# A change to a kernel

A Trainium2 kernel in raw Bass. Each change is traced through the code before it is run; then its result is given, and at the end why.

## The inputs

From the reference program:

~~~python
D_MODEL = 1024
BATCH = 1
SEQ = 256
DEPTH = 2
DEC_BATCH = 8
DEC_SEQ = 8
PAST_LEN = 2048
PAGE_SIZE = 128
N_MIXERS = 2
N_LAYERS_A = (DEPTH + 1) // 2
N_LAYERS_B = DEPTH // 2
A_HEADS = 8
A_KEY = 128
A_VAL = D_MODEL // A_HEADS
B_HEADS = 4
B_KEY = D_MODEL // 2 // B_HEADS
B_VAL = D_MODEL // B_HEADS
B_GATE_RANK = 16
B_GATE_NORMALIZER = 16.0
CHUNK = 16
MEM_LEN = 256
X_HEADS = 4
X_HEAD_DIM = D_MODEL // X_HEADS
N_EXPERTS = 16
N_GROUPS = 4
EXPERTS_PER_GROUP = N_EXPERTS // N_GROUPS
TOP_K = 2
D_EXPERT = 512
DN_ALPHA = (2 * DEPTH) ** 0.25
DN_BETA = (8 * DEPTH) ** -0.25
LN_EPS = 1e-5
RMS_EPS = 1e-6
A_IN = 2 * A_HEADS * A_KEY + A_HEADS * A_VAL + D_MODEL
B_IN = 2 * B_HEADS * B_KEY + B_HEADS * B_VAL + D_MODEL + B_GATE_RANK
kernel_name = "hgrn2_gla_memxattn_grouped_moe_step"
F32 = jnp.float32
_drawn_inputs = setup_inputs
def setup_inputs(seed: int = 0) -> dict:
    key = jax.random.key(seed)
    ks = iter(jax.random.split(key, 32))
    def nrm(shape, scale):
        return jax.random.normal(next(ks), shape, F32) * scale
    D = D_MODEL
    return {
        "x_prompt": nrm((BATCH, SEQ, D), 1.0),
        "x_sample": nrm((DEC_BATCH, DEC_SEQ, D), 1.0),
        "state_hgrn": nrm((N_LAYERS_A, DEC_BATCH, A_HEADS, A_KEY, A_VAL), 0.5),
        "state_gla": nrm((N_LAYERS_B, DEC_BATCH, B_HEADS, B_KEY, B_VAL), 1.0),
        "cache_mem_k": nrm((DEPTH, DEC_BATCH, MEM_LEN, X_HEADS, X_HEAD_DIM), 1.0),
        "cache_mem_v": nrm((DEPTH, DEC_BATCH, MEM_LEN, X_HEADS, X_HEAD_DIM), 1.0),
        "mem_prompt": nrm((BATCH, MEM_LEN, D), 1.0),
        "hgrn_w_in": nrm((N_LAYERS_A, D, A_IN), D ** -0.5),
        "hgrn_lb_logits": nrm((DEPTH + 1, A_HEADS * A_KEY), 0.1),
        "hgrn_norm_g": 1.0 + nrm((N_LAYERS_A, A_VAL), 0.02),
        "hgrn_w_out": nrm((N_LAYERS_A, A_HEADS * A_VAL, D), DN_BETA * (A_HEADS * A_VAL) ** -0.5),
        "gla_w_in": nrm((N_LAYERS_B, D, B_IN), D ** -0.5),
        "gla_w_gk2": nrm((N_LAYERS_B, B_GATE_RANK, B_HEADS * B_KEY), B_GATE_RANK ** -0.5),
        "gla_b_gk2": nrm((N_LAYERS_B, B_HEADS * B_KEY), 0.02),
        "gla_norm_g": 1.0 + nrm((N_LAYERS_B, B_VAL), 0.02),
        "gla_w_out": nrm((N_LAYERS_B, B_HEADS * B_VAL, D), DN_BETA * (B_HEADS * B_VAL) ** -0.5),
        "xattn_w_q": nrm((DEPTH, D, D), D ** -0.5),
        "xattn_w_kv": nrm((DEPTH, D, 2 * D), D ** -0.5),
        "xattn_w_o": nrm((DEPTH, D, D), DN_BETA * D ** -0.5),
        "router_w": nrm((D, N_EXPERTS), D ** -0.5),
        "router_bias": nrm((N_EXPERTS,), 0.01),
        "moe_w_gate": nrm((DEPTH, N_EXPERTS, D, D_EXPERT), D ** -0.5),
        "moe_w_up": nrm((DEPTH, N_EXPERTS, D, D_EXPERT), D ** -0.5),
        "moe_w_down": nrm((DEPTH, N_EXPERTS, D_EXPERT, D), DN_BETA * D_EXPERT ** -0.5),
        "ln_g": 1.0 + nrm((DEPTH, 3, D), 0.02),
        "ln_b": nrm((DEPTH, 3, D), 0.02),
    }
def setup_inputs(seed=0):
    import zlib
    import numpy as np
    out = dict(_drawn_inputs(seed))
    spreads = {}
    factors = {'hgrn_norm_g': 3.232, 'gla_b_gk2': 6.455, 'gla_norm_g': 8.0}
    for name, (base, spread) in spreads.items():
        noise = np.random.default_rng([zlib.crc32(name.encode()), seed]).standard_normal(out[name].shape)
        drawn = base * np.exp(spread * noise) if base else spread * noise
        out[name] = __import__('jax').numpy.asarray(drawn.astype(out[name].dtype))
    for name, factor in factors.items():
        out[name] = (out[name] * factor).astype(out[name].dtype)
    return out
~~~

## The kernel

This version passes the check below. Parts that the changes do not touch are left out, as marked.

~~~python
from contextlib import ExitStack
import concourse.bass as bass
from concourse import mybir
F32 = mybir.dt.float32
F32R = mybir.dt.float32r
I32 = mybir.dt.int32
U32 = mybir.dt.uint32
ACT = mybir.ActivationFunctionType
ALU = mybir.AluOpType
AX_X = mybir.AxisListType.X
P = 128
D = 1024
KT = D // P
LAYERS = 2
PROMPT = 256
# ... lines 16 to 28 left out
NR, NH = 4, 3
NB = 512
GCH = 24
# ... lines 32 to 35 left out
MOE_ORDER = []
# ... lines 37 to 43 left out
MR, MH = 8, 4
# ... lines 45 to 52 left out
    for kind, count in kinds:
# ... lines 54 to 78 left out
def slot_of(k):
    return (k - CHUNKS0) % NR if k < CHUNKS0 else (k - CHUNKS1) % NR
def hi_slot(k):
    return k % NH if k < CHUNKS0 else (k - CHUNKS0) % NH
# ... lines 83 to 108 left out
def at(static, groups, per):
    return static if groups is None else groups * per + static
def decoder_step(nc, a):
    with ExitStack() as ctx:
        def sb(name, shape, dt=F32):
            return ctx.enter_context(nc.sbuf_tensor(name, shape, dt))
        def sem(name):
            return ctx.enter_context(nc.semaphore(name))
        with nc.sbuf_tensor("raw", [P, NR, 4, NB], F32) as raw:
            pass
        w_lo = sb("w_lo", [P, NR, 4, NB], F32R)
        with nc.sbuf_tensor("hi_raw", [P, NH, 4, NB], F32) as hi_raw:
# ... lines 121 to 123 left out
        xt_hi = sb("xt_hi", [P, KT, TILES * P], F32R)
        xt_lo = sb("xt_lo", [P, KT, TILES * P], F32R)
        ln_gb = sb("ln_gb", [P, 2, D])
        ident = sb("ident", [P, P])
        ones = sb("ones", [P, P])
        eps = sb("eps", [P, 1])
        before = sb("before", [P, P])
# ... lines 131 to 158 left out
        ps = ctx.enter_context(nc.psum_tensor("ps", [P, 8, 512], F32))
# ... lines 160 to 162 left out
        st_kv = stage("kv", {"mem": ([P, 2, D], F32), "out": ([P, 2, 2, NB], F32),
# ... lines 164 to 192 left out
        st_raw = stage("moe_in", {"raw": ([P, MR - NR, 4, NB], F32)})
        st_moe = stage("moe", {
            "lo": ([P, MR - NR, 4, NB], F32R), "hi": ([P, MH - NH, 4, NB], F32R),
# ... lines 196 to 206 left out
            "mc": ([P, 1], F32), "mc2": ([P, 1], F32)})
        loaded = [sem(f"w_loaded{i}") for i in range(MR)]
        w_high = sem("w_high")
        w_low = sem("w_low")
        w_used = sem("w_used")
        evac = [sem("evac0"), sem("evac1")]
        xt_ps, xt_h, xt_l, xt_pad = sem("xt_ps"), sem("xt_h"), sem("xt_l"), sem("xt_pad")
# ... lines 214 to 220 stand in the diff
        dve_step, act_step, pool_step = sem("dve_step"), sem("act_step"), sem("pool_step")
        y_out = sem("y_out")
        mx_sig, mx_fg, mx_ln, mx_scan = sem("mx_sig"), sem("mx_fg"), sem("mx_ln"), sem("mx_scan")
        mx_lr, mx_lrc, mx_z, mx_min = sem("mx_lr"), sem("mx_lrc"), sem("mx_z"), sem("mx_min")
        hd_t, hd_e, hd_tab, hd_kp, hd_qp = sem("hd_t"), sem("hd_e"), sem("hd_tab"), sem("hd_kp"), sem("hd_qp")
        hd_lev, hd_carry, hd_sc, hd_tr = sem("hd_lev"), sem("hd_carry"), sem("hd_sc"), sem("hd_tr")
        hd_sel, hd_kt, hd_u, hd_mid, hd_end = sem("hd_sel"), sem("hd_kt"), sem("hd_u"), sem("hd_mid"), sem("hd_end")
        hd_kh, hd_kl, hd_km, hd_vh, hd_vl = sem("hd_kh"), sem("hd_kl"), sem("hd_km"), sem("hd_vh"), sem("hd_vl")
        hd_in, hd_os, hd_sa = sem("hd_in"), sem("hd_os"), sem("hd_sa")
        hd_o, hd_us, hd_ss = sem("hd_o"), sem("hd_us"), sem("hd_ss")
        hd_sq, hd_og, hd_ms, hd_ln, hd_r = sem("hd_sq"), sem("hd_og"), sem("hd_ms"), sem("hd_ln"), sem("hd_r")
        hd_y, hd_hi, hd_fin = sem("hd_y"), sem("hd_hi"), sem("hd_fin")
        s0_in = [sem("s0_in0"), sem("s0_in1")]
        s0_out = [sem("s0_out0"), sem("s0_out1")]
        s_out = [sem("s_out0"), sem("s_out1")]
        at_z = sem("at_z")
        at_v = [sem(f"at_v{i}") for i in range(7)]
        at_tr, at_ka, at_kv = sem("at_tr"), sem("at_ka"), sem("at_kv")
        at_sc, at_max, at_exp, at_p = sem("at_sc"), sem("at_max"), sem("at_exp"), sem("at_p")
        at_vs, at_pt, at_pta, at_ptv, at_pv = sem("at_vs"), sem("at_pt"), sem("at_pta"), sem("at_ptv"), sem("at_pv")
        at_ona, at_onv, at_ot, at_oh, at_ol = sem("at_ona"), sem("at_onv"), sem("at_ot"), sem("at_oh"), sem("at_ol")
        rt_w, rt_c, rt_ps, rt_e, rt_g, rt_pos, rt_n, rt_comb = sem("rt_w"), sem("rt_c"), sem("rt_ps"), sem("rt_e"), sem("rt_g"), sem("rt_pos"), sem("rt_n"), sem("rt_comb")
        mo = [{k: sem(f"mo{l}_{k}") for k in (
# ... lines 244 to 246 left out
        def raw_at(r):
            return raw[:, r] if r < NR else st_raw["raw"][:, r - NR]
        def lo_at(r):
            return w_lo[:, r] if r < NR else st_moe["lo"][:, r - NR]
# ... lines 251 to 254 left out
        def hi_at(r):
            return w_hi[:, r] if r < NH else st_moe["hi"][:, r - NH]
        def high_low_values(l):
            return w_hi[:, hi_slot(in_end(l) + 1)].rearrange("p (f a) n -> p f (a n)", f=2)
        def high_low_keys(l):
            return w_hi[:, hi_slot(in_end(l) + 2), 2, 0:PROMPT].rearrange("p (f k) -> p f k", f=2)
# ... lines 261 to 268 left out
        def block_source(db):
            if db < KV_BLOCKS:
                return a["xattn_w_kv"][db // 4], (db % 4) * NB
            l = 0 if db < BLOCKS0 else 1
            n = db - first_block(l)
            if n < IN_BLOCKS[l]:
                kind, c = block_kind(l, n)
                if l == 0:
                    return a["hgrn_w_in"][0], {"q": 0, "f": 1024, "v": 2048, "gate": 3072}[kind] + c * NB
                return a["gla_w_in"][0], {"q": 0, "k": 512, "v": 1024, "gate": 2048}[kind] + c * NB
            n -= IN_BLOCKS[l]
            w = (a["hgrn_w_out" if l == 0 else "gla_w_out"][0], a["xattn_w_q"][l], a["xattn_w_o"][l])[n // 2]
            return w, (n % 2) * NB
        @block.sync
        def _(sp):
            def load(k, groups, src, dst=None):
                l = 0 if k < CHUNKS0 else 1
                n = k - NR - keys_no(l)
                if k >= CHUNKS0 and k - CHUNKS0 < NR:
                    sp.wait_ge(w_used, at(CHUNKS0 - 7 + slot_of(k), groups, GCH))
                elif 0 <= n < BATCHES:
                    sp.wait_ge(at_tr, 4 * (BATCHES * l + n + 1))
                elif k >= NR:
                    sp.wait_ge(w_used, at(k - NR + 1, groups, GCH))
                sp.dma_start(raw[:, slot_of(k)] if dst is None else dst, src).then_inc(loaded[slot_of(k)], 16)
            def memory(l, kind, n):
                if n == 0:
                    for par in range(2):
                        sp.wait_ge(kv_out[par], 16 * KV_BLOCKS // 2)
                src = a["mem_k_prompt" if kind == "k" else "mem_v_prompt"][l, 0] if n == 0 else a["cache_mem_" + kind][l, n - 1]
                return src.rearrange("(p t) (u h) d -> p t u (h d)", p=P, u=2)
            def values(l, n):
                sp.dma_start(value_at(n).rearrange("p (t u) c -> p t u c", u=2), memory(l, "v", n)).then_inc(at_v[n if n < NH else n - 2], 16)
            def dense(first, last, groups):
                for k in range(first, last):
                    l = 0 if k < CHUNKS0 else 1
                    n = k - keys_no(l)
                    if 0 <= n < KV_CHUNKS:
                        kind, n = ("k", n) if n < BATCHES else ("v", n - BATCHES + NH)
                        load(k, groups, memory(l, kind, n), raw[:, slot_of(k)].rearrange("p (t u) c -> p t u c", u=2))
# ... lines 309 to 313 left out
                        elif (kind, n) == ("v", 4):
                            sp.wait_ge(at_sc, 3 * l + 2)
                            values(l, 5)
                    else:
                        k2 = k - l * KV_CHUNKS - (KV_CHUNKS if n >= KV_CHUNKS else 0)
                        w, col = block_source(k2 // 2)
                        load(k, groups, chunk_of(w, col, k2 % 2))
                        if n == KV_CHUNKS + 1:
                            sp.wait_ge(at_sc, 3 * l + 3)
                            for n in range(6, BATCHES):
                                values(l, n)
            def group(l, base, groups, g, first):
                order = [4, 5, 6, 7, 0, 1, 2, 3] + list(range(MR, GCH)) if first else range(GCH)
                for j in order:
                    what, e, half = MOE_ORDER[j]
# ... lines 329 to 331 left out
                        w = w[expert]
                    else:
                        w = w[bass.ds(expert, 1)].rearrange("a r c -> (a r) c")
                    src = down_rows(w, half) if what == "down" else up_rows(w, half)
                    if first and NR <= j < MR:
                        sp.wait_ge(at_ol, 4 * (l + 1))
                    elif first and j < NR:
                        sp.wait_ge(w_used, at(base - NR + j + 1, groups, GCH))
# ... lines 340 to 347 stand in the diff
            sp.dma_start(x[0:64, 2, :], a["x_sample"].rearrange("b t c -> (b t) c")).then_inc(x_in, 16)
            groups = None
            done = 3
            for l in range(LAYERS):
                H, V, VB, _ = mixer_shape(l)
                m = st_mix[l]
                s_in = a["state_hgrn" if l == 0 else "state_gla"][0]
                s_new = a["state_hgrn_sample" if l == 0 else "state_gla_sample"][0]
                s_fin = a["state_hgrn_prompt" if l == 0 else "state_gla_prompt"][0, 0]
                def state_in(h):
                    n = 8 * l + h
                    if h >= 2:
                        sp.wait_ge(s0_out[n % 2], 16 * (n // 2))
                    sp.dma_start(m["s0"][:, n % 2], s_in[:, h].rearrange("b k v -> k b v")).then_inc(s0_in[n % 2], 16)
                dense(done, in_end(l), groups)
                sp.wait_ge(mx_scan, 8 * l + H)
# ... lines 364 to 367 left out
                for h in range(H):
                    n = 8 * l + h
                    sp.wait_ge(hd_end, n + 1)
                    sp.dma_start(s_fin[h], m["st"][:, n % 2, V:2 * V]).then_inc(s_out[n % 2], 16)
                    sp.wait_ge(hd_ss, us_done(l, h + 1))
                    sp.dma_start(s_new[:, h].rearrange("b k v -> k b v"), m["s0"][:, n % 2]).then_inc(s0_out[n % 2], 16)
# ... lines 374 to 379 left out
                sp.wait_ge(rt_n, l + 1)
                nl = sp.value_load(n_last[0:1, 0:1], min_val=3, max_val=11)
                with sp.Fori(1, nl) as i:
# ... lines 383 to 385 left out
            for par in range(2):
                sp.wait_ge(s_out[par], 16 * 6)
                sp.wait_ge(s0_out[par], 16 * 6)
        @block.gpsimd
        def _(pool):
            steps = [0]
            def link(ins):
                steps[0] += 1
                ins.then_inc(pool_step, 1)
                pool.wait_ge(pool_step, steps[0])
            def select(t, fill, base, pattern, mult, op=ALU.is_ge):
                link(nc.gpsimd.affine_select(out=t, in_=t, compare_op=op, fill=fill, base=base,
                                             pattern=pattern, channel_multiplier=mult))
# ... lines 399 to 404 stand in the diff
                     (w_gk[:, :], a["gla_w_gk2"][0]),
                     (w_lr[:, :, :], a["gla_w_in"][0][:, 3072:3088].rearrange("(k p) n -> p k n", p=P)),
                     (router[:, :, :], a["router_w"].rearrange("(k p) n -> p k n", p=P)),
                     (r_bias[:, :], a["router_bias"].partition_broadcast(P))]
            small += [(lb_rows[:, r, :], a["hgrn_lb_logits"][r].rearrange("(h p) -> p h", p=P)) for r in range(3)]
            with nc.allow_non_contiguous_dma(reason="a few hundred words, once"):
                for dst, src in small:
                    pool.dma_start(dst, src).then_inc(consts_in, 16)
# ... lines 413 to 439 left out
            for c in range(4):
                rows = slice(32 * c, 32 * c + 32)
                link(nc.gpsimd.tensor_copy(mask4[rows, :], mask_f[rows, 4 * c:4 * c + 4]))
                link(nc.gpsimd.tensor_copy(own_rows[rows, 8 * c:8 * c + 8], ident[rows, 40 * c:40 * c + 8]))
            nc.gpsimd.sem_inc(consts, 1)
            for db in range(KV_BLOCKS):
# ... lines 446 to 448 left out
                pool.dma_start(dst[:, :, (c % 2) * NB:(c % 2 + 1) * NB], st_kv["out"][:, par]).then_inc(kv_out[par], 16)
# ... lines 450 to 517 left out
            def head_mask(l, h):
# ... lines 519 to 523 left out
                nc.gpsimd.tensor_tensor(masked_keys(l)[0:96], high_low_keys(l)[0:96].bitcast(F32).unsqueeze(2).to_broadcast([96, 2, 4, P]),
                                        mask4[0:96].unsqueeze(1).unsqueeze(3).to_broadcast([96, 2, 4, P]), ALU.mult).then_inc(hd_km, 1)
# ... lines 526 to 558 left out
        def _(act):
            splits = [0]
            def split(k, groups):
                r = slot_of(k)
                act.wait_ge(loaded[r], at(16 * loads_of(k), groups, 16 * GCH // MR))
# ... lines 564 to 566 left out
                if k >= CHUNKS0 and k - CHUNKS0 < NH:
                    act.wait_ge(w_used, at(CHUNKS0, groups, GCH))
                elif 0 <= k - keys_no(0 if k < CHUNKS0 else 1) - KV_CHUNKS < NH:
                    act.wait_ge(w_used, at(keys_no(0 if k < CHUNKS0 else 1) + BATCHES + 2, groups, GCH))
                elif k >= NH:
                    act.wait_ge(w_used, at(k - NH + 1, groups, GCH))
                nc.scalar.activation(hi_at(hi_slot(k)), raw_at(r), ACT.Copy).then_inc(w_high, 1)
            def split_expert(l, j, g, first):
                base = CHUNKS0 if l == 0 else CHUNKS1
                act.wait_ge(loaded[j % MR], at(16 * moe_loads_of(l, j), g, 16 * GCH // MR))
                act.wait_ge(w_used, at(base if first and j < MH else base + j - MH + 1, g, GCH))
                nc.scalar.activation(hi_at(j % MH), raw_at(j % MR), ACT.Copy).then_inc(w_high, 1)
# ... lines 579 to 582 left out
            def block_out(db, groups, out, ins, func, **kw):
                split_ahead(db, groups)
                act.wait_ge(w_used, at(chunk_no(db) + 2, groups, GCH))
                return nc.scalar.activation(out, ins, func, **kw)
            def transposed(u, tiles):
                for kt in range(KT):
                    act.wait_ge(xt_ps, 8 * u + kt + 1)
                    nc.scalar.activation(xt_hi[:, kt, 0:tiles * P], ps[:, kt % 4, 0:tiles * P], ACT.Copy).then_inc(xt_h, 1)
# ... lines 591 to 596 left out
            def turned(u, t):
                n = live(t)
                per = NB // n
                for half in range(KT // per):
                    act.wait_ge(xt_ps, turns(u, t) + half + 1)
                    nc.scalar.activation(xt_hi[:, per * half:per * (half + 1), t * P:t * P + n],
                                         ps[:, (0, 2, 7)[t] + half, :].rearrange("p (k s) -> p k s", s=n), ACT.Copy).then_inc(xt_h, 1)
            def layer_norm(q, u, moe=False):
                def rows_hi(t):
                    act.wait_ge(ln_done, TILES * q + t + 1)
                    nc.scalar.activation(st_moe["xn_hi"][:, t, :], x[:, t, :], ACT.Copy).then_inc(mo[q // 3]["xh"], 1)
# ... lines 608 to 632 left out
            def head_keys(l, h):
                m, n = st_mix[l], l * 8 + h
                act.wait_ge(hd_tr, n + 1)
                nc.scalar.activation(m["kt"][:, n % 2], ps[:, 2, 0:PROMPT], ACT.Copy).then_inc(hd_kt, 1)
                if h:
                    act.wait_ge(hd_km, n)
                nc.scalar.activation(high_low_keys(l)[0:96], ps[0:96, 2, PROMPT:2 * PROMPT].rearrange("p (f k) -> p f k", f=2), ACT.Copy).then_inc(hd_kh, 1)
            def head_rows(l, h):
                V, m, n = mixer_shape(l)[1], st_mix[l], l * 8 + h
                act.wait_ge(hd_in, n + 1)
                nc.scalar.activation(m["os"][:, 0], ps[:, 5, 0:2 * V], ACT.Copy).then_inc(hd_os, 1)
            def head_mid(l, h):
# ... lines 645 to 648 left out
                nc.scalar.activation(m["st"][:, n % 2, 0:V], ps[:, 3, 0:V], ACT.Copy).then_inc(hd_mid, 1)
# ... lines 650 to 657 left out
            def head_norm(l, h):
                H, V, VB, gs = mixer_shape(l)
                m, n = st_mix[l], l * 8 + h
                act.wait_ge(hd_ms, n + 1)
                if h:
                    act.wait_ge(hd_y, n)
                nc.scalar.activation(m["rn"][:], ps[:, 4, 0:NT], ACT.Ln, bias=eps[:, 0:1], scale=1.0 / V).then_inc(hd_ln, 1)
                act.wait_ge(hd_ln, n + 1)
                nc.scalar.activation(m["rn"][:], m["rn"][:], ACT.Exp, scale=-0.5).then_inc(hd_r, 1)
# ... lines 667 to 673 stand in the diff
                if db >= 2:
                    act.wait_ge(kv_out[par], 16 * (db // 2))
                block_out(db, None, st_kv["out"][:, par], ps[:, 4 * par:4 * par + 2, :], ACT.Copy).then_inc(evac[par], 1)
            transposed(1, TILES)
            act.wait_ge(consts_in, 160)
            nc.scalar.activation(lr_hi[:], w_lr[:], ACT.Copy)
            nc.scalar.activation(r_hi[:], router[:], ACT.Copy).then_inc(rt_w, 1)
            act.wait_ge(consts, 4)
            nc.scalar.activation(lb_rows[:], lb_rows[:], ACT.Exp).then_inc(consts, 1)
            groups = None
            for l in range(LAYERS):
# ... lines 685 to 689 left out
                if l == 1:
                    act.wait_ge(mx_lr, 1)
                    nc.scalar.activation(m["lr_t"][:], ps[0:16, 7, 0:NT], ACT.Copy).then_inc(mx_lrc, 1)
# ... lines 693 to 699 left out
                for nb in range(IN_BLOCKS[l]):
# ... lines 701 to 710 left out
                    elif kind == "v":
# ... lines 712 to 718 left out
                        nc.scalar.activation(m["v"][64:P, 2, c * NB:(c + 1) * NB], ps[0:64, 4 * par + 2, :], ACT.Copy).then_inc(v_high, 1)
# ... lines 720 to 747 left out
                for c in range(2):
# ... lines 749 to 751 left out
                    nc.scalar.activation(t_["qs"][:, 4 * c:4 * c + 4, :, 0:8], ps[:, b4:b4 + 4, PROMPT:NT].rearrange("p c (b i) -> p c b i", b=8),
                                         ACT.Copy).then_inc(evac[d2 % 2], 1)
                def keys_out(n):
                    for s in (0, 2):
# ... lines 756 to 758 left out
                        nc.scalar.activation(t_["kt"][:, n % KT_SLOTS, 2 * s:2 * s + 2, :], ps[:, key_bank(n, s), :].rearrange("p (b m) -> p b m", b=2),
                                             ACT.Copy).then_inc(at_ka, 1)
# ... lines 761 to 768 left out
                def prompt_pt(r):
                    act.wait_ge(at_pt, 8 * l + r + 1)
                    nc.scalar.activation(t_["pt"][:, r % 2, :, (r // 2) * P:(r // 2 + 1) * P],
                                         ps[:, (0, 1, 6, 7)[r], :].rearrange("p (h q) -> p h q", h=XH), ACT.Copy).then_inc(at_pta, 1)
                def samples_pt(r):
                    act.wait_ge(at_pt, 8 * l + 4 + 2 * r + 1)
                    nc.scalar.activation(t_["pts"][:, r, 0], ps[:, 6 - 2 * r, :].rearrange("p (h s) -> p h s", h=XH), ACT.Copy).then_inc(at_pta, 1)
                def rows_out(r):
                    if r == 0:
                        act.wait_ge(w_used, at(keys_no(l) + KV_CHUNKS, groups, GCH))
                    else:
                        act.wait_ge(at_vs, l + 1)
                    nc.scalar.activation(t_["rows"][:, r, 0:NB], ps[:, 6 - 2 * r, :], ACT.Copy).then_inc(at_ona, 1)
                def rows_back(r):
                    act.wait_ge(at_ot, 2 * l + r + 1)
                    nc.scalar.activation(xt_hi[:, :, PROMPT + 32 * r:PROMPT + 32 * r + 32].rearrange("p k (b i) -> p k b i", b=4),
                                         ps[:, 2 - 2 * r:4 - 2 * r, :].rearrange("p a (k b i) -> p (a k) b i", k=4, b=4)[:, :, :, 0:8],
                                         ACT.Copy).then_inc(at_oh, 1)
# ... lines 787 to 800 left out
                for c in range(2):
                    act.wait_ge(at_pv, 2 * l + c + 1)
                    nc.scalar.activation(xt_hi[:, 4 * c:4 * c + 4, 0:PROMPT], ps[:, 2 - 2 * c:4 - 2 * c, :].rearrange("p a (b q) -> p (a b) q", b=2),
                                         ACT.Copy).then_inc(at_oh, 1)
# ... lines 805 to 822 left out
                nc.scalar.activation(m["rt"][:], ps[0:EXPERTS, 4, 0:TILES * P], ACT.Copy).then_inc(rt_c, 1)
# ... lines 824 to 827 left out
                def side(i, what, n, k, bank_no=7):
# ... lines 829 to 832 left out
                    if what == "cw":
                        nc.scalar.activation(m["cw"][:], bank[:, 0:EPG], ACT.Copy).then_inc(s["read"], 1)
                    elif what == "pt":
                        nc.scalar.activation(m["pick_t"][:], bank[:, 0:TILES * P], ACT.Copy).then_inc(s["read"], 1)
                    elif what == "g":
                        nc.scalar.activation(m["xg"][:, n * NB:(n + 1) * NB], bank, ACT.Copy).then_inc(s["read"], 1)
                    else:
                        nc.scalar.activation(xt_hi[:, 4 * n:4 * n + 4, 0:P], bank.rearrange("p (k s) -> p k s", k=4), ACT.Copy).then_inc(s["xgh"], 1)
                def sums_out(g):
                    act.wait_ge(w_used, at(base, g, GCH))
                    nc.scalar.activation(m["y_hi"][:].rearrange("p (a c) -> p a c", a=2), ps[:, 4:6, :], ACT.Copy).then_inc(s["yh"], 1)
                def visit(i, first, last_one):
# ... lines 845 to 848 left out
                    for j in range(GCH):
                        for e in range(EPG):
                            if j == GU_LAST[e]:
                                act.wait_ge(w_used, at(base + j + 1, g, GCH))
                                act.wait_ge(s["h"], i * EPG + e + 1)
                                nc.scalar.activation(m["sil"][:], ps[:, 2 * (e % 2), :], ACT.Silu).then_inc(s["sil"], 1)
                        if j in T_AFTER:
                            e = T_AFTER[j]
                            act.wait_ge(s["t"], i * EPG + e + 1)
                            nc.scalar.activation(m["ht_hi"][:, e % 2], ps[:, 6, :].rearrange("p (k s) -> p k s", k=4), ACT.Copy).then_inc(s["hth"], 1)
# ... lines 859 to 861 left out
                        if first and 4 <= j < 4 + TILES:
                            act.wait_ge(s["xl"], TILES)
                            nc.scalar.activation(x[:, j - 4, :], x[:, j - 4, :], ACT.Copy, scale=ALPHA).then_inc(s["scaled"], 1)
# ... lines 865 to 884 left out
        def _(dve):
            splits, steps = [0], [0]
# ... lines 887 to 890 left out
            def split(k, groups):
                dve.wait_ge(w_high, at(k + 1, groups, GCH))
                nc.vector.tensor_tensor(lo_at(slot_of(k)), raw_at(slot_of(k)), hi_at(hi_slot(k)).bitcast(F32), ALU.subtract).then_inc(w_low, 1)
            def split_expert(k, j, g):
                dve.wait_ge(w_high, at(k + 1, g, GCH))
                nc.vector.tensor_tensor(lo_at(j % MR), raw_at(j % MR), hi_at(j % MH).bitcast(F32), ALU.subtract).then_inc(w_low, 1)
# ... lines 897 to 900 left out
            def block_done(db, groups):
                split_ahead(db, groups)
                dve.wait_ge(w_used, at(chunk_no(db) + 2, groups, GCH))
            def transposed(u, tiles):
                for kt in range(KT):
                    dve.wait_ge(xt_h, 8 * u + kt + 1)
                    nc.vector.tensor_tensor(xt_lo[:, kt, 0:tiles * P], ps[:, kt % 4, 0:tiles * P],
                                            xt_hi[:, kt, 0:tiles * P].bitcast(F32), ALU.subtract).then_inc(xt_l, 1)
# ... lines 909 to 917 left out
            def samples_pad(src):
                nc.vector.tensor_copy(xt_hi[:, :, NT:TILES * P], src).then_inc(xt_pad, 1)
# ... lines 920 to 922 left out
            def add_block(db, groups):
                split_ahead(db, groups)
                dve.wait_ge(w_used, at(chunk_no(db) + 2, groups, GCH))
# ... lines 926 to 933 left out
            def tile_norm(q, t):
# ... lines 935 to 939 left out
                link(nc.vector.scalar_tensor_tensor(out=xt, in0=xt, scalar=mean_var[0:n, t, 0:1], in1=ln_gb[0:n, 0, :],
                                                    op0=ALU.subtract, op1=ALU.mult))
# ... lines 942 to 944 left out
            def turned(u, t):
                n = live(t)
                per = NB // n
                for half in range(KT // per):
                    dve.wait_ge(xt_h, turns(u, t) + half + 1)
                    hi = xt_hi[:, per * half:per * (half + 1), t * P:t * P + n]
                    nc.vector.tensor_tensor(xt_lo[:, per * half:per * (half + 1), t * P:t * P + n],
                                            ps[:, (0, 2, 7)[t] + half, :].rearrange("p (k s) -> p k s", s=n), hi.bitcast(F32), ALU.subtract).then_inc(xt_l, 1)
            def block_norm(db, groups, q, u):
                par = db % 2
                for t in range(TILES):
                    if t < 2:
                        dve.wait_ge(ln_tile, 2 * (q - q // 3) + t + 1)
                    else:
                        dve.wait_ge(w_used, at(chunk_no(db) + 2, groups, GCH))
# ... lines 960 to 964 left out
                        link(ins)
                    link(tile_stats(t, 1))
                    tile_norm(q, t)
                    if t == 1:
                        turned(u, 0)
                turned(u, 1)
                turned(u, 2)
            def inverse(t):
# ... lines 973 to 979 stand in the diff
                if db == 1:
                    dve.wait_ge(consts, 1)
                    dve.wait_ge(consts_in, 160)
                    nc.vector.tensor_tensor(lb_tmp[:], lb_rows[:, 0, :], lb_rows[:, 1, :], ALU.max).then_inc(consts, 1)
                    dve.wait_ge(consts, 2)
                    nc.vector.tensor_tensor(lb_tmp[:], lb_tmp[:], lb_rows[:, 2, :], ALU.max).then_inc(consts, 1)
                    dve.wait_ge(consts, 3)
                    nc.vector.tensor_tensor(lb_rows[:], lb_rows[:], lb_tmp[:].unsqueeze(1).to_broadcast([P, 3, 8]), ALU.subtract).then_inc(consts, 1)
            transposed(1, TILES)
            dve.wait_ge(xt_l, 16)
            samples_pad(xt_lo[:, :, PROMPT:NT].bitcast(F32))
# ... lines 991 to 997 left out
            nc.vector.tensor_tensor(lr_lo[:], w_lr[:], lr_hi[:].bitcast(F32), ALU.subtract)
            nc.vector.tensor_tensor(r_lo[:], router[:], r_hi[:].bitcast(F32), ALU.subtract).then_inc(rt_w, 1)
            groups = None
            for l in range(LAYERS):
# ... lines 1002 to 1008 left out
                def gate_args(c):
                    hs = slice(4 * c, 4 * c + 4)
                    dve.wait_ge(mx_scan, 8 * l + 4 * c + 4)
                    for off, size, mid in ((0, CH, CH // 2), (PROMPT, 8, 4)):
                        end = PROMPT if off == 0 else NT
                        b, lo, hi = (x[:, hs, off:end].rearrange("p h (c i) -> p h c i", i=size) for x in (m["b"], m["e"][:, 0], m["e"][:, 3]))
                        shape = [P, 4, (end - off) // size, size]
                        nc.vector.tensor_tensor(lo, b, b[:, :, :, mid:mid + 1].to_broadcast(shape), ALU.subtract)
                        ins = nc.vector.tensor_tensor(hi, b[:, :, :, size - 1:size].to_broadcast(shape), b, ALU.subtract)
# ... lines 1018 to 1110 left out
                def head_keys_low(h):
# ... lines 1112 to 1114 left out
                    nc.vector.tensor_tensor(keys, ps[64:96, 2, PROMPT:2 * PROMPT].rearrange("p (f k) -> p f k", f=2), keys.bitcast(F32), ALU.subtract).then_inc(hd_kl, 1)
                def values_low():
# ... lines 1117 to 1119 left out
                    nc.vector.tensor_tensor(out[32:64, 1, :], v[96:P, 2, :], out[96:P, 0, :].bitcast(F32), ALU.subtract).then_inc(hd_vl, 1)
# ... lines 1121 to 1137 left out
                def head_out(h):
# ... lines 1139 to 1141 left out
                    nc.vector.tensor_tensor(m["y"][:], m["y"][:], m["rn"][:].unsqueeze(1).to_broadcast([P, VB, NT]), ALU.mult).then_inc(hd_y, 1)
# ... lines 1143 to 1145 left out
                    nc.vector.tensor_tensor(xt_hi[:, rows, NT:TILES * P], m["y"][:, :, PROMPT:NT], xt_hi[:, rows, PROMPT:NT].bitcast(F32), ALU.subtract).then_inc(hd_fin, 1)
# ... lines 1147 to 1185 left out
                        nc.vector.tensor_copy(t_["kt"][:, n % KT_SLOTS, 2 * s:2 * s + 2, :],
                                              ps[:, key_bank(n, s), :].rearrange("p (b m) -> p b m", b=2)).then_inc(at_kv, 1)
# ... lines 1188 to 1192 left out
                def normalise(t):
# ... lines 1194 to 1196 left out
                    nc.vector.tensor_tensor(pp, pp, t_["rs"][:, t, :].unsqueeze(2).to_broadcast([P, XH, MEM]), ALU.mult).then_inc(at_p, 1)
# ... lines 1198 to 1204 left out
                def rows_out(r):
                    if r == 0:
                        dve.wait_ge(w_used, at(keys_no(l) + KV_CHUNKS, groups, GCH))
                    else:
                        dve.wait_ge(at_vs, l + 1)
                    nc.vector.tensor_copy(t_["rows"][:, r, NB:D], ps[:, 7 - 2 * r, :]).then_inc(at_onv, 1)
                def rows_back(r):
# ... lines 1212 to 1216 left out
                    nc.vector.tensor_tensor(xt_hi[:, :, NT + 32 * r:NT + 32 * r + 32].rearrange("p k (b i) -> p k b i", b=4), bank, high, ALU.subtract).then_inc(at_ol, 1)
# ... lines 1218 to 1237 left out
                for c in range(2):
                    dve.wait_ge(at_oh, 4 * l + c + 1)
                    nc.vector.tensor_tensor(xt_lo[:, 4 * c:4 * c + 4, 0:PROMPT], ps[:, 2 - 2 * c:4 - 2 * c, :].rearrange("p a (b q) -> p (a b) q", b=2),
                                            xt_hi[:, 4 * c:4 * c + 4, 0:PROMPT].bitcast(F32), ALU.subtract).then_inc(at_ol, 1)
# ... lines 1242 to 1244 left out
                nc.vector.engine_nop().then_inc(w_low, KV_CHUNKS)
                nc.vector.engine_nop().then_inc(w_high, KV_CHUNKS)
# ... lines 1247 to 1254 left out
                for t in range(TILES):
                    dve.wait_ge(s["xh"], t + 1)
                    nc.vector.tensor_tensor(m["xn_lo"][:, t, :], x[:, t, :], m["xn_hi"][:, t, :].bitcast(F32), ALU.subtract).then_inc(s["xl"], 1)
# ... lines 1258 to 1308 left out
                def side(i, what, n, k, bank_no=7):
# ... lines 1310 to 1314 left out
                        V_.tensor_tensor(cols, cols, bank[0:rows], ALU.add).then_inc(s["read"], 1)
# ... lines 1316 to 1324 left out
                    elif what == "t":
                        dve.wait_ge(s["xgh"], 2 * i + n + 3)
                        V_.tensor_tensor(xt_lo[:, 4 * n:4 * n + 4, 0:P], bank.rearrange("p (k s) -> p k s", k=4),
                                         xt_hi[:, 4 * n:4 * n + 4, 0:P].bitcast(F32), ALU.subtract).then_inc(s["read"], 1)
                def sums_out(i):
                    dve.wait_ge(s["yh"], i)
                    V_.tensor_tensor(m["y_lo"][:].rearrange("p (a c) -> p a c", a=2), ps[:, 4:6, :],
                                     m["y_hi"][:].rearrange("p (a c) -> p a c", a=2).bitcast(F32), ALU.subtract).then_inc(s["yl"], 1)
                def visit(i, first, last_one):
# ... lines 1334 to 1337 left out
                    for j in range(GCH):
# ... lines 1339 to 1343 left out
                        if j in T_AFTER:
                            e = T_AFTER[j]
                            dve.wait_ge(s["hth"], i * EPG + e + 1)
                            V_.tensor_tensor(m["ht_lo"][:, e % 2], ps[:, 6, :].rearrange("p (k s) -> p k s", k=4),
                                             m["ht_hi"][:, e % 2].bitcast(F32), ALU.subtract).then_inc(s["htl"], 1)
# ... lines 1349 to 1391 left out
                if l == 0:
                    turned(4, 1)
                    turned(4, 2)
                    dve.wait_ge(xt_l, turns(4, 2) + 1)
                    samples_pad(xt_lo[:, :, PROMPT:NT].bitcast(F32))
                    for k in range(NH):
                        split(CHUNKS0 + k, groups)
                    splits[0] += NH
        @block.tensor
        def _(pe):
            mm = nc.tensor.matmul
            def three(out, hi_w, lo_w, hi_x, lo_x, start, stop, x_moves, shared=False):
                for n, (w, v) in enumerate(((hi_w, hi_x), (hi_w, lo_x), (lo_w, hi_x)) if x_moves else
                                           ((hi_w, hi_x), (lo_w, hi_x), (hi_w, lo_x))):
                    lhs, rhs = (w, v) if x_moves else (v, w)
                    ins = mm(out, lhs, rhs, start=start and n == 0, stop=stop and n == 2, skip_group_check=shared)
                return ins
            def tile_products(par, r, rh, kc, kt, t):
                start, stop = kt == 0, kt == KT - 1
                if t == 2:
                    if kt:
                        mm(ps[0:64, 4 * par + 2, :], xt_hi[:, kt, PROMPT:NT], w_lo[:, r, kc, :], start=False, stop=False)
                    ins = mm(ps[:, 4 * par + 2, :], xt_hi[:, kt, PROMPT:TILES * P], w_hi[:, rh, kc, :], start=start, stop=stop)
                    if kt == 0:
                        ins = mm(ps[0:64, 4 * par + 2, :], xt_hi[:, kt, PROMPT:NT], w_lo[:, r, kc, :], start=False, stop=False)
                    return ins
                toks = slice(t * P, (t + 1) * P)
                return three(ps[:, 4 * par + t, :], w_hi[:, rh, kc, :], w_lo[:, r, kc, :], xt_hi[:, kt, toks], xt_lo[:, kt, toks], start, stop, False)
            def dense(db, groups, mode, tiles=TILES, heads=None):
                par = db % 2
                if db >= 2:
# ... lines 1423 to 1432 stand in the diff
                        if mode == "T":
                            for n in range(4):
                                cols = slice(n * P, (n + 1) * P)
                                ins = three(ps[:, 4 * par + n, 0:NT], w_hi[:, rh, kc, cols], w_lo[:, r, kc, cols],
                                            xt_hi[:, kt, 0:NT], xt_lo[:, kt, 0:NT], start, stop, True)
                        else:
                            for t in range(tiles):
                                ins = tile_products(par, r, rh, kc, kt, t)
                    ins.then_inc(w_used, 1)
            def tile_block(db, groups, t):
# ... lines 1443 to 1445 left out
                for half in range(2):
                    k = chunk_no(db) + half
                    if t == 0:
                        pe.wait_ge(w_low, at(k + 1, groups, GCH))
                    r, rh = slot_of(k), hi_slot(k)
                    for kc in range(4):
                        kt = 4 * half + kc
                        ins = tile_products(par, r, rh, kc, kt, t)
                if t < 2:
                    ins.then_inc(ln_tile, 1)
                else:
                    ins.then_inc(w_used, 2)
            def keep_busy(count, bank):
                pe.wait_ge(rt_w, 1)
                rows = r_hi[:].rearrange("p k e -> p (k e)")
                for n in range(count):
                    mm(ps[:, bank, :].rearrange("p (a c) -> p a c", a=4), rows, rows.unsqueeze(1).to_broadcast([P, 4, P]), start=True, stop=True)
            def turn(q, u, t):
                pe.wait_ge(ln_done, TILES * q + t + 1)
                n = live(t)
                per = NB // n
                for kt in range(KT):
                    ins = nc.tensor.transpose(ps[:, (0, 2, 7)[t] + kt // per, (kt % per) * n:(kt % per + 1) * n], x[0:n, t, kt * P:(kt + 1) * P], ident[0:n, 0:n])
                    if kt % per == per - 1:
                        ins.then_inc(xt_ps, 1)
                if t == 2:
                    keep_busy(5, 5 if q % 3 < 2 else 4)
                    pe.wait_ge(xt_l, turns(u, t) + 1)
# ... lines 1474 to 1484 left out
            def transpose_in(u, src, tiles):
                for kt in range(KT):
                    if kt >= 4:
                        pe.wait_ge(xt_l, 8 * u + kt - 3)
                    for t in range(tiles):
                        ins = nc.tensor.transpose(ps[:, kt % 4, t * P:(t + 1) * P], src[:, t, kt * P:(kt + 1) * P], ident[:])
                    ins.then_inc(xt_ps, 1)
                pe.wait_ge(xt_l, 8 * u + 8)
            def head_scores(l, h):
# ... lines 1494 to 1504 left out
                for b in range(4):
                    t, r = b // 2, 64 * (b % 2)
                    col = PROMPT + t * P + r + 32
                    mm(ps[r:r + 32, bank, col:col + 32], lev[:, 128 + 32 * b:160 + 32 * b], lev[:, 32 * b:32 * b + 32], start=True, stop=True)
                for t in range(2):
                    col = PROMPT + t * P + 64
                    mm(ps[0:64, bank, col:col + 64], lev[:, 384 + 64 * t:448 + 64 * t], lev[:, 256 + 64 * t:320 + 64 * t], start=True, stop=True)
                mm(ps[64:P, bank, PROMPT:PROMPT + 64], m["k"][:, h, PROMPT:NT], m["q"][:, h, PROMPT:NT], start=True, stop=True).then_inc(hd_sc, 1)
# ... lines 1513 to 1544 left out
            def head_output(l, h):
# ... lines 1546 to 1554 left out
                for vb in range(VB):
                    vc = slice(h * V + vb * P, h * V + (vb + 1) * P)
                    for t in range(2):
                        mm(ps[:, b0 + vb, t * P:(t + 1) * P], m["v"][:, t, vc], sc[:, t * P:(t + 1) * P], start=t == 0, stop=True, skip_group_check=True)
                    mm(ps[:, b0 + vb, PROMPT:NT], m["v"][64:P, 2, vc], sc[64:P, PROMPT:NT], start=False, stop=True, skip_group_check=True)
                pe.wait_ge(hd_mid, n + 1)
                pe.wait_ge(hd_carry, n + 1)
                for vb in range(VB):
                    mm(ps[:, b0 + vb, P:PROMPT], st[:, vb * P:(vb + 1) * P], lev[:, 512:640], start=False, stop=True, skip_group_check=True)
                pe.wait_ge(hd_os, n + 1)
                for vb in range(VB):
                    for r in range(2):
                        ins = mm(ps[:, b0 + vb, PROMPT + 32 * r:PROMPT + 32 * r + 32], m["os"][:, 0, r * V + vb * P:r * V + (vb + 1) * P], own_rows[:],
                                 start=False, stop=True, skip_group_check=True)
                ins.then_inc(hd_o, 1)
            def head_samples(l, h, turns_of):
                V, VB, m, n = mixer_shape(l)[1], mixer_shape(l)[2], st_mix[l], l * 8 + h
                per = NB // V
# ... lines 1573 to 1579 left out
                for f in turns_of:
                    if f >= 2:
                        pe.wait_ge(hd_ss, us_done(l, h) + f - 1)
                    for j in range(per):
                        ins = mm(ps[:, 4 + f % 2, j * V:(j + 1) * V], keys[0:96, f % 2, (f // 2) * per + j, :], values[0:96, f % 2, h * V:(h + 1) * V],
                                 start=True, stop=True)
                    ins.then_inc(hd_us, 1)
            def head_mean(l, h):
                H, V, VB, _ = mixer_shape(l)
                m, n = st_mix[l], l * 8 + h
                if VB == 1:
                    pe.wait_ge(hd_sq, n + 1)
                else:
                    pe.wait_ge(hd_sa, h + 1)
# ... lines 1594 to 1601 stand in the diff
            pe.wait_ge(consts_in, 160)
            pe.wait_ge(x_in, 32)
            pe.wait_ge(x_pad, 1)
            for par in range(2):
                pe.wait_ge(evac[par], KV_BLOCKS // 2)
            transpose_in(1, x, TILES)
            groups = None
            for l in range(LAYERS):
                H, V, VB, _ = mixer_shape(l)
                m = st_mix[l]
                if l == 1:
                    for kt in range(KT):
                        ins = three(ps[0:16, 7, 0:NT], lr_hi[:, kt, :], lr_lo[:, kt, :], xt_hi[:, kt, 0:NT], xt_lo[:, kt, 0:NT], kt == 0, kt == KT - 1, True)
                    ins.then_inc(mx_lr, 1)
                    pe.wait_ge(mx_lrc, 1)
                    for hh in range(4):
                        mm(ps[:, 4 + hh, 0:NT], w_gk[:, hh * P:(hh + 1) * P], m["lr_t"][:], start=True, stop=True).then_inc(mx_z, 1)
# ... lines 1619 to 1653 left out
                def keys_in(n):
                    k = keys_no(l) + n
                    pe.wait_ge(loaded[slot_of(k)], at(16 * loads_of(k), groups, 16 * GCH // MR))
# ... lines 1657 to 1701 left out
                def sample_values(r):
# ... lines 1703 to 1705 left out
                    for n in range(4 * r + 1, 4 * r + 5):
# ... lines 1707 to 1710 left out
                        else:
                            pe.wait_ge(loaded[slot_of(k)], at(16 * loads_of(k), groups, 16 * GCH // MR))
# ... lines 1713 to 1718 left out
                    if r == 0:
                        ins.then_inc(w_used, KV_CHUNKS)
# ... lines 1721 to 1804 left out
                def visit(i, first, last_one):
# ... lines 1806 to 1809 left out
                    for j, (what, e, half) in enumerate(MOE_ORDER):
                        hi, lo = hi_at(j % MH), lo_at(j % MR)
# ... lines 1812 to 1821 left out
                        pe.wait_ge(w_low, at(base + j + 1, g, GCH))
# ... lines 1823 to 1831 left out
                        ins.then_inc(w_used, 1)
# ... lines 1833 to 1882 left out
~~~

## The check

Each version is built for the chip and then run in the instruction-level simulator with its race detector on. The run must end, and the outputs must be finite and agree with the reference within bounds. A version can fail by a data race, a semaphore race, a deadlock, NaN or inf, wrong values, a read of memory that it has not written, or a refusal by the build. The simulator fills memory that was never written with NaN and refuses most reads of bytes that still belong to an earlier tile.

## Change 1, to the kernel above

~~~diff
--- before.py
+++ after.py
@@ -214,7 +214,9 @@
         v_high = sem("v_high")
         consts_in, consts = sem("consts_in"), sem("consts")
         ident_made = sem("ident_made")
-        mem_in, x_in, x_pad = sem("mem_in"), sem("x_in"), sem("x_pad")
+        mem_in, x_in, x_pad = [sem("mem_in0"), sem("mem_in1")], sem("x_in"), sem("x_pad")
+        first_in = [sem(f"first_in{i}") for i in range(3)]
+        first_high, first_low = sem("first_high"), sem("first_low")
         kv_out = [sem("kv_out0"), sem("kv_out1")]
         ln_tile = sem("ln_tile")
         ln_in, ln_var, ln_rstd, ln_done = sem("ln_in"), sem("ln_var"), sem("ln_rstd"), sem("ln_done")
@@ -340,8 +342,12 @@
                     else:
                         sp.wait_ge(w_used, at(base + j - MR + 1, groups, GCH))
                     sp.dma_start(raw_at(j % MR), src).then_inc(loaded[j % MR], 16)
-            sp.dma_start(st_kv["mem"][:, :, :], a["mem_prompt"][0].rearrange("(t p) c -> p t c", p=P)).then_inc(mem_in, 16)
-            for k in range(3):
+            for t in range(2):
+                sp.dma_start(st_kv["mem"][:, t, :], a["mem_prompt"][0, t * P:(t + 1) * P, :]).then_inc(mem_in[t], 16)
+            w, col = block_source(0)
+            for kc in range(4):
+                sp.dma_start(raw[:, 0, kc, :], w[kc * P:(kc + 1) * P, col:col + NB]).then_inc(first_in[kc] if kc < 3 else loaded[0], 16)
+            for k in range(1, 3):
                 w, col = block_source(k // 2)
                 load(k, None, chunk_of(w, col, k % 2))
             sp.dma_start(x[:, 0:2, :], a["x_prompt"][0].rearrange("(t p) c -> p t c", p=P)).then_inc(x_in, 16)
@@ -399,6 +405,7 @@
             link(nc.gpsimd.memset(ident[:], 0.0))
             select(ident[:], 1.0, 0, [[-1, P]], 1, ALU.not_equal)
             nc.gpsimd.sem_inc(ident_made, 1)
+            pool.wait_ge(w_used, 1)
             small = [(gain_a[:, :], a["hgrn_norm_g"].rearrange("o p -> p o")),
                      (gain_b[:, :], a["gla_norm_g"].rearrange("o (c p) -> p (o c)", p=P)),
                      (b_gk[:, :], a["gla_b_gk2"].rearrange("o (c p) -> p (o c)", p=P)),
@@ -667,7 +674,21 @@
                 act.wait_ge(hd_y, n + 1)
                 nc.scalar.activation(xt_hi[:, h * VB:(h + 1) * VB, 0:NT], m["y"][:], ACT.Copy).then_inc(hd_hi, 1)
             nc.scalar.preload_act_table_set("natural_log_exp_and_others")
-            transposed(0, 2)
+            def memory_rows(t, half):
+                act.wait_ge(xt_ps, 4 * t + 2 * half + 2)
+                nc.scalar.activation(xt_hi[:, 4 * half:4 * half + 4, t * P:(t + 1) * P], ps[:, 4 + 2 * t + half, :].rearrange("p (k s) -> p k s", s=P),
+                                     ACT.Copy).then_inc(xt_h, 2)
+            def first_piece(kc):
+                act.wait_ge(first_in[kc] if kc < 3 else loaded[0], 16)
+                nc.scalar.activation(hi_at(0)[:, kc, :], raw_at(0)[:, kc, :], ACT.Copy).then_inc(first_high if kc < 3 else w_high, 1)
+            memory_rows(0, 0)
+            memory_rows(0, 1)
+            memory_rows(1, 0)
+            first_piece(0)
+            memory_rows(1, 1)
+            for kc in range(1, 4):
+                first_piece(kc)
+            splits[0] = 1
             split_ahead(-1, None)
             for db in range(KV_BLOCKS):
                 par = db % 2
@@ -973,7 +994,22 @@
                 link(nc.vector.tensor_scalar(t, t, 1.0, None, ALU.add))
                 link(nc.vector.reciprocal(t, t))
             nc.vector.memset(x[64:P, 2, :], 0.0).then_inc(x_pad, 1)
-            transposed(0, 2)
+            def memory_rows(t, half):
+                dve.wait_ge(xt_h, 4 * t + 2 * half + 2)
+                hi = xt_hi[:, 4 * half:4 * half + 4, t * P:(t + 1) * P]
+                nc.vector.tensor_tensor(xt_lo[:, 4 * half:4 * half + 4, t * P:(t + 1) * P], ps[:, 4 + 2 * t + half, :].rearrange("p (k s) -> p k s", s=P),
+                                        hi.bitcast(F32), ALU.subtract).then_inc(xt_l, 2)
+            def first_piece(kc):
+                dve.wait_ge(first_high if kc < 3 else w_high, kc + 1 if kc < 3 else 1)
+                nc.vector.tensor_tensor(lo_at(0)[:, kc, :], raw_at(0)[:, kc, :], hi_at(0)[:, kc, :].bitcast(F32), ALU.subtract).then_inc(first_low if kc < 3 else w_low, 1)
+            memory_rows(0, 0)
+            memory_rows(0, 1)
+            memory_rows(1, 0)
+            first_piece(0)
+            memory_rows(1, 1)
+            for kc in range(1, 4):
+                first_piece(kc)
+            splits[0] = 1
             split_ahead(-1, None)
             for db in range(KV_BLOCKS):
                 split_ahead(db, None)
@@ -1423,10 +1459,17 @@
                     pe.wait_ge(evac[par], db // 2)
                 for half in range(2):
                     k = chunk_no(db) + half
-                    pe.wait_ge(w_low, at(k + 1, groups, GCH))
+                    if k == 0:
+                        pe.wait_ge(xt_l, 6)
+                    else:
+                        pe.wait_ge(w_low, at(k + 1, groups, GCH))
+                    if k == 1:
+                        pe.wait_ge(xt_l, 8)
                     r, rh = slot_of(k), hi_slot(k)
                     for kc in range(4):
                         kt = 4 * half + kc
+                        if k == 0:
+                            pe.wait_ge(first_low if kc < 3 else w_low, kc + 1 if kc < 3 else 1)
                         if heads is not None:
                             pe.wait_ge(hd_fin, heads[0] + kt // heads[1] + 1)
                         start, stop = kt == 0, kt == KT - 1
@@ -1594,8 +1637,17 @@
                 pe.wait_ge(hd_ss, us_done(l, h + 1))
                 mm(ps[:, 4, 0:NT], ones[:], m["sq"][:, 0, :], start=True, stop=True).then_inc(hd_ms, 1)
             pe.wait_ge(ident_made, 1)
-            pe.wait_ge(mem_in, 16)
-            transpose_in(0, st_kv["mem"], 2)
+            def warm(count):
+                for n in range(count):
+                    mm(ps[:, 2, :].rearrange("p (a c) -> p a c", a=4), ident[:], ident[:].unsqueeze(1).to_broadcast([P, 4, P]), start=True, stop=True)
+            for t in range(2):
+                warm((2, 1)[t])
+                pe.wait_ge(mem_in[t], 16)
+                for kt in range(KT):
+                    ins = nc.tensor.transpose(ps[:, 4 + 2 * t + kt // 4, (kt % 4) * P:(kt % 4 + 1) * P], st_kv["mem"][:, t, kt * P:(kt + 1) * P], ident[:])
+                    if kt % 4 == 3:
+                        ins.then_inc(xt_ps, 2)
+            warm(1)
             for db in range(KV_BLOCKS):
                 dense(db, None, "N", 2)
             pe.wait_ge(consts, 1)
~~~

### Trace

**Step 1. Hunks in order.**
- Semaphores: `mem_in` becomes a pair; `first_in` (3), `first_high` and `first_low` are new.
- Sync: memory rows arrive in two DMAs; chunk 0 arrives in four pieces into `raw[:, 0, kc, :]`, on `first_in[0..2]` and `loaded[0]`; the loop covers k = 1, 2.
- Pool: `wait_ge(w_used, 1)` before the small DMAs.
- ACT: `memory_rows` and `first_piece` replace `transposed(0, 2)`, over banks 4 to 7, `xt_hi`, slot 0; `splits[0] = 1`.
- DVE: the matching pair, writing `xt_lo` and `lo_at(0)`.
- PE dense: k = 0 waits `xt_l` 6 and each piece; k = 1 waits `xt_l` 8.
- PE start: `warm` into bank 2, transposes into banks 4 to 7.

**Step 2. Are the transposes and their counts sound?** PE does t = 0 into banks 4, 5 and t = 1 into banks 6, 7, adding 2 to `xt_ps` after each bank: 2, 4, 6, 8. ACT waits `4*t + 2*half + 2` = 2, 4, 6, 8. It adds 2 to `xt_h`, and DVE waits for the same four values before reading that bank, so ACT and DVE are never in one bank together. `xt_ps`, `xt_h` and DVE's `xt_l` each come to 8, which is the old total, so the later waits with u = 1, `8 * u + kt + 1` among them, still fit.

**Step 3. Does dense read finished `xt` columns?** Chunk 0 needs kt 0 to 3 of both tiles: rows (0,0) and (1,0). DVE does (0,0), (0,1), (1,0), so `xt_l` 6 covers them. Chunk 1 needs (0,1) and (1,1); `xt_l` 8 covers them. Block 0 writes banks 0 and 1. Block 1 writes banks 4 and 5, whose last readers finished before `xt_l` 8.

**Step 4. Warm matmuls.** They read `ident` after `ident_made` and write bank 2, columns 4 × 128 = 512 fp32, one bank. The next printed writer of bank 2 is `transpose_in(1, ...)`, on the same engine; the Trainium skill states that matmuls start and complete in program order. Closed.

**Step 5. Does the Pool wait close a cycle?** `w_used` 1 needs chunk 0, the memory rows and `ident_made`, and `ident_made` is raised before the wait. DVE needs `consts_in` 160 only at db = 1, and PE later still. The small list has 7 + 3 = 10 entries, 160. No cycle.

**Step 6. Is chunk 0 in slot 0?** The new lines fix it: `raw[:, 0, kc, :]`, `loaded[0]`, `raw_at(0)`, `lo_at(0)`, `hi_at(0)`. PE still uses `r, rh = slot_of(k), hi_slot(k)`. `hi_slot(0)` = 0 % 3 = 0. But `slot_of(0)` is `(0 - CHUNKS0) % NR`, so it is 0 only if `CHUNKS0` is a multiple of 4. The definition is left out, but printed lines determine it.

**Step 7. The value of `CHUNKS0`.**
- KV blocks: `a["xattn_w_kv"][db // 4]`, two layers of 2048 / 512 = 4 blocks, so 8.
- Layer 0 input: q, f, v, gate start at 0, 1024, 2048, 3072 of `A_IN` = 4096, so 8 blocks. Then `(…w_out, xattn_w_q, xattn_w_o)[n // 2]` gives 6. Total 22 blocks, 44 chunks.
- Key and value chunks: `memory` takes n = 0 for the prompt and 1 to 8 for the batches, so `BATCHES` = 9. Value chunks begin at `n - BATCHES + NH`, that is v = 3. `at_v[n if n < NH else n - 2]` with 7 semaphores covers 0, 1, 2 and 5 to 8, leaving exactly v = 3, 4 for `load`. `KV_CHUNKS` = 11.
- `k2 = k - l * KV_CHUNKS - (...)` shows that these are numbered among the chunks, and `ins.then_inc(w_used, KV_CHUNKS)` counts them.

So `CHUNKS0` = 44 + 11 = 55. A cross-check: `w_used` reaches 55 before layer 0's experts, the `base` on which `split_expert` waits for its first chunks.

**Step 8. Consequence for slots.** `slot_of(0)` = -55 % 4 = 1; `slot_of(1)` = 2; `slot_of(2)` = 3; `slot_of(3)` = 0. The passing code loaded chunk 0 by `load(0, ...)` into slot 1. Now it goes into slot 0, the slot of chunk 3.

**Step 9. What does chunk 3 do?** With `done = 3`, `dense(done, in_end(l), groups)` calls `load(3, None, ...)`. In `load`, k < `CHUNKS0`; n = 3 - 4 - keys_no(0) is negative; `k >= NR` is false. No wait is made. The DMA writes `raw[:, 0]` while only the two memory DMAs, the pieces of chunk 0, chunks 1 and 2 and the two `x` DMAs stand before it on the queue. No printed wait of SP separates it from the four pieces.

The Trainium skill states that two DMAs on one queue are not ordered in their writes without a completion wait. So chunk 3's write and the four piece writes are unordered on the same bytes of `raw[:, 0]`. It is also unordered with ACT's `first_piece` reads and with DVE's reads and its writes of `lo_at(0)`. `raw` is released with `pass` just before `w_lo` is created with the same size, which suggests that they share bytes; the race does not depend on it.

**Step 10. Further effects.** Both the kc = 3 piece and chunk 3 add 16 to `loaded[0]`, and `first_piece(3)` waits for 16, which increments of either can meet: a semaphore race. PE, after `first_low` 1, reads `w_lo[:, 1, 0, :]`; slot 1 has no writer yet, since the next chunk there is 4, whose load waits `w_used` 1. That is a read of unwritten memory.

**Step 11. Weighing.** The counts, banks and Pool wait close. The fixed slot 0 does not agree with `slot_of(0)` = 1. At least three faults follow. The overlapping DMA writes come from SP's opening issue sequence, with no wait on the way, and are met before PE gets as far as its first product; the ambiguous `loaded[0]` wait and the read of slot 1 come after. The forecast is a data race on `raw[:, 0]`, with the semaphore race and the unwritten read as rivals. The remaining doubt is that `CHUNKS0` was derived from printed lines, its definition being left out.

Verdict before the run: it fails with a data race (chance of passing: 6 in 100).

### Result

The version read memory that it had not written, or went out of bounds.

~~~text
RuntimeError: Attempt to read data for sbuf tensor w_lo (id: 7) accessed memory that's uninitialized
~~~

## Trying a fix

Steps 8 and 10 found this fault: `w_lo` is unwritten in slot 1, which `r = slot_of(k)` selects for chunk 0. The 7 is the tensor's id; no slot is printed. Pieces, semaphore and both splits must use `slot_of(0)`. `hi_at(0)` already agrees with `hi_slot(0)` = 0.

~~~diff
--- before.py
+++ after.py
@@ -347,5 +347,5 @@
             w, col = block_source(0)
             for kc in range(4):
-                sp.dma_start(raw[:, 0, kc, :], w[kc * P:(kc + 1) * P, col:col + NB]).then_inc(first_in[kc] if kc < 3 else loaded[0], 16)
+                sp.dma_start(raw[:, slot_of(0), kc, :], w[kc * P:(kc + 1) * P, col:col + NB]).then_inc(first_in[kc] if kc < 3 else loaded[slot_of(0)], 16)
             for k in range(1, 3):
                 w, col = block_source(k // 2)
@@ -680,6 +680,6 @@
                                      ACT.Copy).then_inc(xt_h, 2)
             def first_piece(kc):
-                act.wait_ge(first_in[kc] if kc < 3 else loaded[0], 16)
-                nc.scalar.activation(hi_at(0)[:, kc, :], raw_at(0)[:, kc, :], ACT.Copy).then_inc(first_high if kc < 3 else w_high, 1)
+                act.wait_ge(first_in[kc] if kc < 3 else loaded[slot_of(0)], 16)
+                nc.scalar.activation(hi_at(0)[:, kc, :], raw_at(slot_of(0))[:, kc, :], ACT.Copy).then_inc(first_high if kc < 3 else w_high, 1)
             memory_rows(0, 0)
             memory_rows(0, 1)
@@ -1002,5 +1002,5 @@
             def first_piece(kc):
                 dve.wait_ge(first_high if kc < 3 else w_high, kc + 1 if kc < 3 else 1)
-                nc.vector.tensor_tensor(lo_at(0)[:, kc, :], raw_at(0)[:, kc, :], hi_at(0)[:, kc, :].bitcast(F32), ALU.subtract).then_inc(first_low if kc < 3 else w_low, 1)
+                nc.vector.tensor_tensor(lo_at(slot_of(0))[:, kc, :], raw_at(slot_of(0))[:, kc, :], hi_at(0)[:, kc, :].bitcast(F32), ALU.subtract).then_inc(first_low if kc < 3 else w_low, 1)
             memory_rows(0, 0)
             memory_rows(0, 1)
~~~

Each piece now lands and is split in the slot that PE reads. Chunk 3 has slot 0 to itself, and chunk 4 reuses slot 1 only after `w_used` 1, so `loaded[slot_of(0)]` counts 16 from piece 3 alone before that. No semaphore total changes. The remaining risk is a second fault hidden behind the early stop, perhaps in a left-out line that relies on the old start order; the printed counts and banks close, so a pass is likely. Chance of passing: 87 in 100.

The patched version passed the check.

The run shows that the check passes once chunk 0's pieces, its split and PE's reads share the slot that `slot_of(0)` gives. The sentence "No semaphore total changes" holds only against the kernel before change 1: the patch moves the 16 of piece 3 from `loaded[0]` back to `loaded[1]`. It is a cure, with no wait added, and the pieces, the warm matmuls and the Pool wait all stay. `hi_at(0)` is still a literal, right only because `hi_slot(0)` is 0. The three hunks were not tested singly, and the patched version was not run on a chip.

## Why change 1 failed

The deciding rule is the code's own: producer and consumer of a chunk must use the same ring slot. The earlier kernel kept it because `load`, `split` and `dense` all took the slot of chunk 0 from `slot_of(k)`. On a chip, by the code's logic, PE would multiply leftover bytes as the low weights, and chunk 3 would overwrite slot 0 unordered (not run).

The trace in hindsight. Step 11 went wrong, in the ranking: "The overlapping DMA writes come from SP's opening issue sequence, with no wait on the way, and are met before PE gets as far as its first product". Step 10 had named the exact read, yet the trace treated it as a further effect. The words "The counts, banks and Pool wait close" in step 11 are also too broad: piece 3 adds its 16 to `loaded[0]` and not to `loaded[1]`, so neither total is that of the earlier kernel.

Step 11 assumed that SP issues chunk 3's load before PE gets as far as its first product. The read of slot 1 lacks a writer on every schedule, since the load of chunk 4 waits for PE; the conflict of chunk 3 with the four pieces is one of missing order. In this run the read was met first. That the read has no writer could be seen in `sp.wait_ge(w_used, at(k - NR + 1, groups, GCH))` with k = 4.

The race and the double use of `loaded[0]` follow from the code, but the failing run shows neither. The patched version has neither: chunk 0 goes to slot 1, and chunk 3 is the first in slot 0 and on `loaded[0]`. Steps 7 and 8, which give 55 and slot 1, hold by the printed lines; the definition of `CHUNKS0` is left out, and the patch does not rest on its value.

To carry over. Where a change replaces a ring helper by a literal slot, evaluate the helper for that index and compare every producer with the consumer. Count a matmul's read that has no writer on any schedule as a certain fault, whatever unordered pairs stand beside it.
